# A change to a kernel

A Trainium2 kernel in raw Bass. Each change is traced through the code before it is run; then its result is given, and at the end why.

## The inputs

From the reference program:

~~~python
D_MODEL = 1024
BATCH = 1
SEQ = 1024
DEPTH = 1
N_MIXERS = 2
N_HGRN_LAYERS = (DEPTH + N_MIXERS - 1) // N_MIXERS
N_ATTN_LAYERS = (DEPTH - 1 + N_MIXERS - 1) // N_MIXERS
HGRN_HEAD_DIM = 128
HGRN_HEADS = D_MODEL // HGRN_HEAD_DIM
HGRN_CHUNK = 64
ATTN_HEADS = 16
ATTN_HEAD_DIM = D_MODEL // ATTN_HEADS
DILATED_GROUPS = ((128, 1), (512, 4), (2048, 16))
N_GROUPS = len(DILATED_GROUPS)
ATTN_BLOCK = 128
MLP_HIDDEN = 4 * D_MODEL
NORM_EPS = 1e-6
GRID_W = 64
CTX_LEN = 256
N_FOURIER_GROUPS = 4
FOURIER_GROUP_DIM = 128
FOURIER_WIDTH = N_FOURIER_GROUPS * FOURIER_GROUP_DIM
NA_HEADS = 8
HEAD_DIM = 64
NA_WIDTH = NA_HEADS * HEAD_DIM
IN_WIDTH = FOURIER_WIDTH + 3 * NA_WIDTH
WIN_ROWS = 8
WIN_COLS = 16
N_BRANCHES = 2
D_FF = 4 * D_MODEL
ROPE_THETA = 10000.0
N_MOD = 6
_drawn_inputs = setup_inputs
def setup_inputs(seed=0):
    out = dict(first_inputs(seed))
    for name, value in second_inputs(seed + 1).items():
        if name != "x":
            out[name + "_2"] = value
    return out
def setup_inputs(seed=0):
    import zlib
    import numpy as np
    out = dict(_drawn_inputs(seed))
    spreads = {}
    factors = {'norm_mix': 3.234,
     'norm_mlp': 3.302,
     'norm_final': 3.012,
     'hgrn_out_norm': 4.915,
     'norm1_g_2': 8.0,
     'norm2_g_2': 10.05,
     'q_norm_g_2': 8.0,
     'k_norm_g_2': 8.0,
     'rpb_2': 8.0}
    for name, (base, spread) in spreads.items():
        noise = np.random.default_rng([zlib.crc32(name.encode()), seed]).standard_normal(out[name].shape)
        drawn = base * np.exp(spread * noise) if base else spread * noise
        out[name] = __import__('jax').numpy.asarray(drawn.astype(out[name].dtype))
    for name, factor in factors.items():
        out[name] = (out[name] * factor).astype(out[name].dtype)
    return out
~~~

## The kernel

This version passes the check below. Parts that the changes do not touch are left out, as marked.

~~~python
from contextlib import ExitStack
import numpy as np
import concourse.bass as bass
from concourse import mybir
F = mybir.dt.float32
R = mybir.dt.float32r
U8 = mybir.dt.uint8
ALU = mybir.AluOpType
ACT = mybir.ActivationFunctionType
AX = mybir.AxisListType.X
P = 128
T = 1024
EPS = 1e-6
NEG = -1.0e30
# ... lines 15 to 23 left out
    def tick(self, key, by=1):
        self.counted[key] = self.counted.get(key, 0) + by
        return self.handle, by
    def at(self, key):
        return self, 0 if self.value is None else self.value[key]
    def upto(self, number):
        return self, 0 if self.value is None else max(v for k, v in self.value.items() if k[0] <= number)
# ... lines 31 to 45 left out
    def then_inc(self, *a):
        return self
# ... lines 48 to 53 left out
    def wait_ge(self, *ats):
        for sem, value in ats:
            if value > self.known.get(sem.name, 0):
                self.known[sem.name] = value
                self.e.wait_ge(sem.handle, value)
def build(nc, xT, vecs, w_in, w_out, m_w1, m_w2, ctxT, c_d, w_ada, w_in2, gains, biasE, biasM, w_gate, w_fo, w_ao,
          w_o2, m2_w1, m2_w1T, m2_w2, ident_d, masks_d, rope_d, dft_d, cd_d, out):
    with ExitStack() as ctx:
# ... lines 62 to 66 left out
        SA = WSA + 32768
        CA = SA + 65536
        def at(name, shape, dt, off):
            return nc.alloc_sbuf_tensor_at(name, shape, dt, offset=off)
# ... lines 71 to 102 left out
        psum = [ctx.enter_context(nc.psum_tensor(f"ps{i}", [P, 1024], F)) for i in range(4)]
# ... lines 104 to 111 left out
        Qb, Kb = [sa("q0", 2), sa("q1", 4)], [sa("k0", 5), sa("k1", 7)]
# ... lines 113 to 125 left out
        pair_raw = [at(f"pair{i}", [P, 2048], F, o) for i, o in enumerate((WRA, WSA))]
# ... lines 127 to 134 left out
        S_ = lambda i: SA + 4096 * i
# ... lines 136 to 162 left out
        kcT = at("kcT", [P, 4, 256], F, R1A + 24576)
# ... lines 164 to 171 left out
        Z = [[[sa(f"Z{z}{a}{b}", (8, 12)[z] + 2 * a + b, R) for b in range(2)] for a in range(2)]
# ... lines 173 to 176 left out
        mid_z = [at(f"mid{b}", [P, 4], R, spare + 3072 + 32 * b) for b in range(2)]
# ... lines 178 to 180 left out
        be = [at(f"be{i}", [P, 14, 64], F, aA + 3584 * i) for i in range(2)]
        bm = [at(f"bm{i}", [P, 9, 64], F, aA + 7168 + 2304 * i) for i in range(2)]
        pr = [at(f"pr{i}", [P, 896], F, o) for i, o in enumerate((spare, aA + 11776, SA + 4096, SA + 2 * 4096))]
        pt = [[at(f"pt{i}{x}", [P, 896], F, o) for x, o in enumerate(of)]
              for i, of in enumerate(((S_(14), S_(14) + 3584), (S_(0), S_(3))))]
        qTs, kTs = (qT, at("qT1", [P, 2, T], F, S_(8))), (kT, at("kT1", [P, 2, T], F, S_(10)))
# ... lines 187 to 219 left out
        for half in range(2):
# ... lines 221 to 287 left out
        S = Sems()
# ... lines 289 to 307 left out
        ADA = [("vector", 0, 0), *(("row", 0, j) for j in range(16)), ("vector", 0, 0), *(("row", 0, j) for j in range(16, 48)),
               ("vector", 1, 0), *(("row", 1, j) for j in range(16)), *(("shift", 0, j) for j in range(32))]
# ... lines 310 to 314 left out
        def window(i):
            half, c, j = i // 16, i // 8 % 2, ORDER[i % 8]
            mid = 2 <= j <= 5
            return half, c, j, mid, (2 * j - 4 if mid else 0 if j < 2 else 8), 576 if mid else 512
# ... lines 319 to 338 left out
        def gproduct_full(s):
            b, key = PS["gproduct", s]
            return S("ps_full", b).at(key)
# ... lines 342 to 350 left out
        def g4(t):
            return t[:].rearrange("p (g n) -> p g n", g=4)
        def frequencies(Y, of, par, j):
            v = Y[:].rearrange("p g (n two) -> p g n two", two=2)[:, :, :, par]
            if j == 0:
                return [(v[:, :, 0:256], g4(of))]
            if par:
                return [(v[:, :, 511:255:-1], g4(of))]
            return [(v[:, :, 256], g4(of)[:, :, 0]), (v[:, :, 511:256:-1], g4(of)[:, :, 1:])]
# ... lines 360 to 379 left out
        def full_at(name, part=0):
            b, occ = PS[name]
            return S("ps_full", b).at((occ, part))
# ... lines 383 to 390 left out
        def weight_full(n):
# ... lines 392 to 394 left out
            return S("ps_full", b).at(key)
        def product_full(s):
            b, key = PS["product", s]
            return S("ps_full", b).at(key)
# ... lines 399 to 459 left out
        def tensor_program(pe):
# ... lines 461 to 481 left out
            def full(i, b, occ, part=0):
                i.then_inc(*S("ps_full", b).tick((occ, part)))
# ... lines 484 to 617 left out
            def sums(name, stat, a, acc_t, last_t, n=T, ring="all"):
# ... lines 619 to 624 left out
                for p, c in enumerate(parts):
                    pe.wait_ge(sq_of(stat).at((stat, 7, p, a)))
                    e.matmul(psum[b][:, c], ones[:], last_t[:, c], start=False, stop=True).then_inc(
                        *S("ps_full", b).tick((occ, p)))
# ... lines 629 to 652 left out
            for p, c in enumerate(HALF):
                e.matmul(psum[b][:, c], ones[:], t1[:, c], start=True, stop=True).then_inc(*S("ps_full", b).tick((occ, p)))
            first_part((6, 7), first[1:])
            steps = {}
            def level(h, lev):
# ... lines 658 to 663 left out
                if lev < 2:
                    pe.wait_ge(S("k0").at(h), S("q0").at(h))
# ... lines 666 to 684 left out
            def tail(h, phase):
# ... lines 686 to 704 left out
                else:
                    for p, c in enumerate(HALF):
# ... lines 707 to 709 left out
                        e.matmul(psum[b][:, c], onesR[:], sq_l[:, c], start=False, stop=True).then_inc(
                            *S("ps_full", b).tick((occ, p)))
# ... lines 712 to 772 left out
            def product(s):
                x, q = SEQ[s]
                early = q % 16 < 2
                if x == 1:
                    PS["pair", q] = q % 2, filled[q % 2]
                    filled[q % 2] += 1
                    if early:
                        empty(*PS["pair", q])
# ... lines 781 to 799 left out
                b, occ = PS["other" if x == 2 else "pair", q]
# ... lines 801 to 813 left out
                i.then_inc(*S("ps_full", b).tick(key))
# ... lines 815 to 821 left out
            def final_sums(hf):
# ... lines 823 to 825 left out
                for a in range(2):
                    pe.wait_ge(sum_of(5, a).at((5, n)))
                    e.matmul(psum[b][:, HALF[a]], ones[:], facc[a][:, HALF[hf]], start=True, stop=True).then_inc(
                        *S("ps_full", b).tick((occ, a)))
            def stream(j):
                for i, x in enumerate(SX):
# ... lines 832 to 854 left out
                    for g in range(8 * i, 8 * i + together):
# ... lines 856 to 863 left out
                            sums("ctx_norm", 4, 0, cacc, csq, 256, ring="ctx")
                        for n in range(3):
                            ready(g, n)
                            mk = [(m, k) for m in range(4) for k in range(2)]
                            for m, k in sorted(mk, key=lambda t: t[1]) if n < 2 else mk:
                                a, b = parts(g, m, k)[n]
                                done = n == 2 and k == 1
                                last = done and g % 8 == 7
                                ins = e.matmul(o(m), a, b, start=not cont and g == 8 * i and n == 0 and k == 0, stop=last,
                                               skip_group_check=cont)
                                if last or done and m == 3:
                                    ins.then_inc(*S("ps_full", banks[m // 2]).tick(
                                        (PS[stream_bank(j, x, m)][1], 10 * g + m % 2)))
                    if together < 8:
                        for m in range(4):
                            if m == 1 and not j:
                                final_sums(1)
                            for g in range(8 * i + together, 8 * i + 8):
                                for n in range(3):
                                    ready(g, n)
                                    for k in range(2):
                                        a, b = parts(g, m, k)[n]
                                        last = g % 8 == 7 and n == 2 and k == 1
                                        ins = e.matmul(o(m), a, b, start=False, stop=last, skip_group_check=True)
                            ins.then_inc(*S("ps_full", banks[m // 2]).tick((PS[stream_bank(j, x, m)][1], 10 * g + m % 2)))
            last_proj(0, HO)
            mlp(0)
            run(tm("ctx_v0", HC, 2, ring="ctx"))
            final_sums(0)
            rings["all"][1] = 2
            run(tm("ctx_v1", HC, 2))
            run(tm("ctx_k0", HC, 2))
            run(tm("ctx_k1", HC, 2))
            def turn(name, src, nt, at_):
                b, occ = take((name, "T"))
                empty(b, occ)
                pe.wait_ge(at_)
                for cb in range(2):
                    for t in range(nt):
                        i = e.transpose(psum[b][:, 128 * (cb * nt + t):128 * (cb * nt + t) + 128],
                                        src[:, 256 * t + 128 * cb:256 * t + 128 * cb + 128], ident[:])
                full(i, b, occ)
            run(tm("u0", H2, low_last=True))
            g = tm("u1", H2)
            for _ in range(16):
                next(g)
            turn("ctx_k0", ck[0][0], 2, S("heads").at((0, 0)))
            turn("ctx_k1", ck[1][0], 2, S("heads").at((0, 1)))
            run(g)
            def dft():
                wp = {}
                for par in range(2):
                    for cs in range(2):
                        n, wh, wl = weight(("dft", par, cs), 4)
                        b, occ = take(("dft", par, cs))
                        WL[n] = b, (occ, 0)
                        wp[par, cs] = n, wh, wl, b, occ
                for g0 in (0, 2):
                    for (par, cs), (n, wh, wl, b, occ) in wp.items():
                        if g0 == 0:
                            empty(b, occ)
                        pe.wait_ge(S("w_hi").at(n), S("u_hi").at((128 * g0, par)), S("u_lo").at((128 * g0, par)))
                        for g in (g0, g0 + 1):
                            o = psum[b][:, 256 * g:256 * g + 256]
                            gs = slice(128 * g, 128 * g + 128)
                            for k in range(4):
                                e.matmul(o, U[par][0][:, k, gs], wh[:, k, :], start=k == 0, stop=False)
                                pe.wait_ge(lo_of(n))
                                e.matmul(o, U[par][0][:, k, gs], wl[:, k, :], start=False, stop=False)
                                i = e.matmul(o, U[par][1][:, k, gs], wh[:, k, :], start=False, stop=k == 3)
                        if g0 == 2:
                            full(i, b, occ)
            def channels(par, j):
# ... lines 937 to 943 stand in the diff
                    for cs in range(2):
                        m = CD[j + 1 if cs else 0]
                        pe.wait_ge(out_at(("dft", par, cs), 0))
                        if j == 1 and par == 0:
                            pe.wait_ge(S("mid_hi").at(1), S("mid_lo").at(1))
                        e.matmul(o, m[0], z[cs][0][:, gs], start=cs == 0, stop=False)
                        e.matmul(o, m[1], z[cs][0][:, gs], start=False, stop=False)
                        pe.wait_ge(out_at(("dft", par, cs), 1))
                        i = e.matmul(o, m[0], z[cs][1][:, gs], start=False, stop=cs == 1)
                full(i, b, occ)
            dft()
            for par, j in CHAN:
                channels(par, j)
            def gate_product(s):
                x, q = SEQG[s]
                if x == 1:
                    PS["gpair", q] = q % 2, filled[q % 2]
                    filled[q % 2] += 1
                    if q < 2:
                        empty(*PS["gpair", q])
                    else:
                        pe.wait_ge(S("gate_copy").at(GSTEP[4, q - 2]))
                elif x == 5 and q >= 2:
                    pe.wait_ge(S("gc_sum").at(4 * (q - 2) + 3))
                elif x == 2:
                    PS["gother", q] = 2, filled[2]
                    filled[2] += 1
                    if q < 2:
                        empty(*PS["gother", q])
                    else:
                        pe.wait_ge(S("gc_sum").at(4 * (q - 2)))
                elif x in (6, 7, 4):
                    pe.wait_ge(S("gate_copy").at(GSTEP[{6: 1, 7: 6, 4: 7}[x], q]))
                elif x == 3:
                    pe.wait_ge(S("gc_sum").at(4 * q + 1))
                b, occ = PS["gother" if x == 2 else "gpair", q]
                c = HALF[q % 2] if x == 2 else HALF[int(x in (3, 5))]
                o, first = psum[b][:, c], x in (1, 2, 5)
                key = occ, (1, 5, 6, 7, 4, 3).index(x) if x != 2 else 0
                PS["gproduct", s] = b, key
                h, l = (t[gring(s)][:].rearrange("p (k m) -> p k m", k=4) for t in (Ah, Al))
                of = gate_block(x) if x < 4 else [(Th[x][:, k, :], Tl[x][:, k, :]) for k in range(4)]
                pe.wait_ge(S("a_part_hi").at((1, s)), S("a_part_lo").at((1, s)))
                if x > 3:
                    pe.wait_ge(S("t_hi").at((5, 6, 7, 4).index(x)), S("t_lo").at((5, 6, 7, 4).index(x)))
                for k, (bh, bl) in enumerate(of):
                    e.matmul(o, h[:, k, :], bh, start=first and k == 0, stop=False, skip_group_check=not first)
                    e.matmul(o, l[:, k, :], bh, start=False, stop=False, skip_group_check=not first)
                    i = e.matmul(o, h[:, k, :], bl, start=False, stop=k == 3, skip_group_check=not first)
                i.then_inc(*S("ps_full", b).tick(key))
            for s in range(NG):
                gate_product(s)
            rings["all"][1] = 3
            def qk(i):
                half, c, j, mid, r0, L = window(i)
                occs = []
                for x in range(2):
                    PS["qk", i, x] = x, filled[x]
                    occs.append(filled[x])
                    empty(x, filled[x])
                    filled[x] += 1
                k0, na = 64 * r0, 320 if mid else 256
                pe.wait_ge(out_at(((half, ("q", 1)), "T")), out_at(((half, ("k", 1)), "T")), S("kcT").at(0))
# ... lines 1007 to 1018 stand in the diff
                PS["tr", i, x] = b, occ
                empty(b, occ)
                filled[b] += 1
                ps, p_ = psum[b], pr[(2 * i + x) % 4]
                pe.wait_ge(S("soft_norm").at((i, x)))
                for n in range(4):
                    o = e.transpose(ps[:, 128 * n:128 * n + 128], p_[:, 256 + 128 * n:384 + 128 * n], ident[:])
                full(o, b, occ, 0)
# ... lines 1027 to 1033 stand in the diff
                half, c, j, mid, r0, L = window(i)
                t0, p_, V_ = r0 // 2, pt[i % 2], Vxs[half]
                if i:
                    pe.wait_ge(S("o_free").at(i - 1))
                else:
                    empty(3, filled[3])
                pe.wait_ge(out_at(("tr", i, 0)), out_at(("tr", i, 1)), out_at(((half, "v"), 1)), S("vc").at(0))
                O = lambda x: psum[3][64 * x:64 * x + 64, 0:128]
                hs = lambda x: slice(64 * (2 * c + x), 64 * (2 * c + x) + 64)
                for n in range(4):
                    for x in range(2):
                        e.matmul(O(x), V_[:, t0 + n, hs(x)], p_[x][:, 128 * n:128 * n + 128], start=n == 0, stop=False)
                for n in range(2):
                    for x in range(2):
                        o = e.matmul(O(x), vc[:, n, 256 * half + 64 * (2 * c + x):256 * half + 64 * (2 * c + x) + 64],
                                     p_[x][:, 512 + 128 * n:640 + 128 * n], start=False, stop=n == 1 and not mid)
                if mid:
                    for x in range(2):
                        o = e.matmul(O(x), V_[:, t0 + 4, hs(x)], p_[x][:, 768:896], start=False, stop=True)
                o.then_inc(*S("o_full").tick(i))
            fo_w = [None]
            def fo_piece(p):
                i, late = divmod(p, 2)
                m, hf = divmod(i, 2)
                if i % 4 == 0 and not late:
                    fo_w[0] = weight(("w_fo", m), 4)
                n, wh, wl = fo_w[0]
                t, c, ms = psum[3][:, 512:1024], HALF[hf], slice(128 * (m % 2), 128 * (m % 2) + 128)
                if not late:
                    if i:
                        pe.wait_ge(S("fo_free").at(i - 1))
                    else:
                        empty(3, filled[3])
                    pe.wait_ge(S("w_hi").at(n), lo_of(n))
                for k in ((2, 3) if late else (0, 1)):
                    pe.wait_ge(S("fy_hi").at(k), S("fy_lo").at(k))
                    e.matmul(t, wh[:, k, ms], Yh[:, k, c], start=k == 0, stop=False)
                    e.matmul(t, wl[:, k, ms], Yh[:, k, c], start=False, stop=False)
                    x = e.matmul(t, wh[:, k, ms], Yl[:, k, c], start=False, stop=k == 3)
                if late:
                    x.then_inc(*S("fo_full").tick(i))
                    GL[n] = i
            for half in range(2):
                nm = lambda x: (half, x)
                late = None
                for which in ("q", "k", "v"):
                    g = tm(nm(which), H2)
                    for s in range(2):
                        if (half, which) == (0, "q"):
                            pe.wait_ge(S("gate_copy").at(GSTEP[4, 6 + s]), S("gc_sum").at(4 * (6 + s) + 3))
                        for n in range(16):
                            next(g)
                            if (half, which, s, n) == (1, "v", 1, 3):
                                qk(0)
                        if late:
                            turn(nm(late), a2, 4, S("heads").at((half + 1, "qk".index(late[0]), late[1])))
                        late = (which, s) if which != "v" else None
            for i in range(1, NP):
                qk(i)
                tr(i - 1, 0)
                if i >= FO:
                    fo_piece(i - FO)
                tr(i - 1, 1)
                if i > 1:
                    pv(i - 2)
            rings["all"][1] = 3
            OA = Operand(8, yah, yal, (), on_dve)
            OA.hi_at = lambda k, hf=1: S("ya_hi").at(k)
            OA.lo_at = lambda k: S("ya_lo").at(k)
            w = weight(("w_ao", 0), 4)
            ao = [take(("ao", m)) for m in range(2)]
            for b, occ in ao:
                WL[w[0]] = b, (occ, 0)
# ... lines 1107 to 1154 left out
        def sync_program(sp):
# ... lines 1156 to 1363 left out
            e.dma_start(kcT[:], kc_d).then_inc(*S("kcT").tick(0, 16))
# ... lines 1365 to 1367 left out
            def load_bias(pair, tables, name, of):
                for x in range(2):
                    e.dma_start(tables[x][:], of[2 * pair + x]).then_inc(*S(name).tick(pair, 16))
# ... lines 1371 to 1373 left out
            for half in range(2):
                for which in ("q", "k", "v"):
                    feed(upto(((half, which), 1)))
                if half == 0:
                    load_bias(0, be, "be", biasE)
                    load_bias(0, bm, "bm", biasM)
            sp.wait_ge(full_at(((1, "v"), 1)), S("y_out").at(0))
            e.dma_start(Yb[:], y_d).then_inc(*S("y_in").tick(0, 16))
            for i in range(1, NP + 1):
                pair = (i - 1) // 8 + 1
                if i % 8 == 4 and pair < 4:
                    sp.wait_ge(S("soft_max").at((i - 1, 1)))
                    load_bias(pair, be, "be", biasE)
                if i % 8 == 0 and pair < 4:
                    sp.wait_ge(S("soft_max").at((i - 1, 1)))
                    load_bias(pair, bm, "bm", biasM)
# ... lines 1390 to 1411 left out
        def scalar_program(act):
# ... lines 1413 to 1476 left out
            for kind, h, i in MIX:
# ... lines 1478 to 1515 left out
                elif kind == "level" and i:
# ... lines 1517 to 1524 left out
                    act.wait_ge(S("k0").at(h))
# ... lines 1526 to 1775 left out
            for a in range(3):
                e.activation(CD[a][0], cdr[:, a, :], ACT.Copy).then_inc(*S("cd_hi").tick(a))
# ... lines 1778 to 1804 left out
            def dft_hi(par, cs):
                name, z = ("dft", par, cs), Z[par][cs][0]
                feed(upto(name))
                act.wait_ge(full_at(name))
                if par:
                    act.wait_ge(S("u_lo").at((256, 1)), S("u_hi").at((256, 1)), S("cd_lo").at(2))
                of = tile(name)
                if par == 0 and cs == 1:
                    e.activation(mid_z[0][:], g4(of)[:, :, 0], ACT.Copy).then_inc(*S("mid_hi").tick(0))
                    e.activation(g4(z)[:, :, 1:], g4(of)[:, :, 1:], ACT.Copy).then_inc(*freed(name, 0))
                else:
                    e.activation(z[:], of[:], ACT.Copy).then_inc(*freed(name, 0))
            act.wait_ge(S("kc_out").at(0), S("vc_out").at(0), S("heads").at((0, 1)), S("cd_lo").at(2))
# ... lines 1818 to 1823 left out
            e.activation(g4(Z[0][0][0])[:, :, 0], mid_z[0][:].bitcast(F), ACT.Copy).then_inc(*S("mid_hi").tick(1))
# ... lines 1825 to 1862 left out
            def soft(i, x):
                L, z = window(i)[-1], 32 + 8 * ((2 * i + x) % 4)
                col_ = lambda c: small[:, z + c:z + c + 1]
                p_, ps = pr[(2 * i + x) % 4], psum[x]
                act.wait_ge(S("soft_max").at((i, x)))
                e.activation(p_[:, 0:256], ps[:, 768:1024], ACT.Exp, bias=col_(2),
                             accum_out=col_(4)).then_inc(*freed(("qk", i, x)))
# ... lines 1870 to 1904 left out
            for half in range(2):
                late = None
                for which in ("q", "k", "v"):
                    for s in range(2):
                        if s and (half, which) != (1, "v"):
                            feed(upto(((half, which), 1)))
                        if late:
# ... lines 1912 to 1915 left out
                            e.activation({"q": qTs, "k": kTs}[lw][half][:, :, tc], p3, ACT.Copy).then_inc(*freed(name))
# ... lines 1917 to 1927 left out
                        key = (half + 1, "qk".index(which), s)
                        if key > (1, 0, 0):
                            h_, w_, s_ = last_key
                            act.wait_ge(full_at(((h_ - 1, ("qk"[w_], s_)), "T")))
# ... lines 1932 to 1980 left out
        def vector_program(dve):
# ... lines 1982 to 2047 left out
            def modulation(u):
# ... lines 2049 to 2055 left out
                if kind == "row":
# ... lines 2057 to 2063 left out
            for kind, h, i in MIX:
# ... lines 2065 to 2068 left out
                elif kind == "f_end":
# ... lines 2070 to 2077 left out
                    e.scalar_tensor_tensor(Kb[0][:], Kb[0][:], oml[:, h:h + 1], rstd1[:], ALU.mult, ALU.mult).then_inc(
                        *S("k0").tick(h))
# ... lines 2080 to 2493 left out
            for a in range(3):
                dve.wait_ge(S("cd_hi").at(a), S("cdr").at(0))
                e.tensor_tensor(CD[a][1], cdr[:, a, :], CD[a][0].bitcast(F), ALU.subtract).then_inc(*S("cd_lo").tick(a))
# ... lines 2497 to 2509 left out
            def dft_lo(par, cs):
                name, z = ("dft", par, cs), Z[par][cs]
# ... lines 2512 to 2514 left out
                if par == 0 and cs == 1:
                    dve.wait_ge(S("mid_hi").at(0))
                    e.tensor_tensor(mid_z[1][:], g4(of)[:, :, 0], mid_z[0][:].bitcast(F), ALU.subtract).then_inc(
                        *S("mid_lo").tick(0))
                    e.tensor_tensor(g4(z[1])[:, :, 1:], g4(of)[:, :, 1:], g4(z[0])[:, :, 1:].bitcast(F),
# ... lines 2520 to 2527 left out
            e.tensor_copy(g4(Z[0][0][1])[:, :, 0], mid_z[1][:].bitcast(F)).then_inc(*S("mid_lo").tick(1))
# ... lines 2529 to 2534 left out
                        dve.wait_ge(S("a_part_hi").at((1, GSTEP[5, q - 1])), S("a_part_lo").at((1, GSTEP[5, q - 1])),
                                    S("ga_sum").at(GSTEP[6, q - 1]))
                    else:
                        dve.wait_ge(full_at(("dft", 0, 1)))
                    i = e.tensor_tensor(Xs[:], r[:, 1024:1536], r[:, 1536:2048], ALU.add)
                elif x == 6:
                    dve.wait_ge(S("ga_sum").at(GSTEP[5, q]))
                    if q:
                        dve.wait_ge(S("a_part_hi").at((1, GSTEP[6, q - 1])), S("a_part_lo").at((1, GSTEP[6, q - 1])),
                                    S("ga_sum").at(GSTEP[4, q - 1]))
                    i = e.tensor_tensor(Ys[:], Xs[:], r[:, 0:512], ALU.subtract)
                elif x == 7:
                    dve.wait_ge(S("ga_sum").at(GSTEP[5, q]))
                    i = e.tensor_tensor(r[:, 1024:1536], r[:, 0:512], r[:, 1024:1536], ALU.subtract)
                elif x == 4:
                    dve.wait_ge(S("a_part_hi").at((1, GSTEP[2, q])), S("a_part_lo").at((1, GSTEP[2, q])), S("ga_sum").at(GSTEP[6, q]))
                    i = e.tensor_tensor(r[:, 512:1024], r[:, 512:1024], Ys[:], ALU.subtract)
                else:
                    return
                i.then_inc(*S("ga_sum").tick(s))
            def ga_part(s):
                x, q = SEQG[s]
                dve.wait_ge(S("a_part_hi").at((1, s)), gring_free(s), gpiece_at(x, q))
                e.tensor_tensor(Al[gring(s)][:], gpiece(x, q), Ah[gring(s)][:].bitcast(F), ALU.subtract).then_inc(
                    *S("a_part_lo").tick((1, s)))
            def gate_sum(s):
                x, q = SEQG[s]
                if x not in (2, 7, 3):
                    return
                n, t, hf = GOUT[x]
                dve.wait_ge(gproduct_full(s), S("gate_copy").at(GSTEP[{2: 1, 7: 7, 3: 6}[x], q]))
                if q >= 2:
                    dve.wait_ge(S("moved", n + 4 * (q % 2)).at((2, q - 1)))
                ps = psum[2][:, HALF[q % 2]] if x == 2 else psum[q % 2][:, HALF[1]]
                e.tensor_tensor(gst[q % 2][n][:], {2: p1b, 7: gvb, 3: gwb[q % 2]}[x][:], ps, ALU.add).then_inc(
                    *S("gc_sum").tick(4 * q + n))
            ga_sum(1)
            ga_part(0)
            ga_sum(2)
            ga_part(1)
            ga_part(2)
            dve.wait_ge(S("t_low").at(0))
            t_sum(7, 0, Tr[7][:], block(Hh, 4, 1), block(Hh, 0, 1), ALU.subtract)
            t_sum(7, 9, Tr[7][:], Tr[7][:], Tlow[:], ALU.add)
            for n in range(NG + 1):
                if n + 4 < NG:
                    ga_sum(n + 4)
                if n:
                    gate_sum(n - 1)
                if n + 3 < NG:
                    ga_part(n + 3)
                if n == 0:
                    t_lo(7)
                elif n == 1:
                    dve.wait_ge(full_at(("chan", 0, 1)))
                    t_sum(4, 0, Tr[4][:], block(Hh, 4, 0), Th[6][:].bitcast(F), ALU.subtract)
                elif n == 2:
                    t_sum(4, 1, Tr[4][:], Tr[4][:], Tl[6][:].bitcast(F), ALU.subtract)
                elif n == 3:
                    t_sum(4, 9, Tr[4][:], Tr[4][:], block(Hl, 4, 0), ALU.add)
                elif n == 4:
                    t_lo(4)
                if n == NG - 2:
                    feed(G0 + 2)
            feed(G0 + 4)
            def soft(i, x):
                half, c, j, mid, r0, L = window(i)
                z, pair = 32 + 8 * ((2 * i + x) % 4), 2 * half + c
                col_ = lambda c: small[:, z + c:z + c + 1]
                p_, ps = pr[(2 * i + x) % 4], psum[x]
                i0 = r0 - 2 * j + 6
                bias = (bm[x][:] if mid else be[x][:, i0:i0 + 8, :]).rearrange("p a b -> p (a b)")
                dve.wait_ge(full_at(("qk", i, x)))
# ... lines 2608 to 2614 stand in the diff
                    dve.wait_ge(full_at(((1, ("k", 1)), "T")))
                e.tensor_tensor_reduce(p_[:, 256:256 + L], ps[:, 768 - L:768], bias, 1.0, col_(0), ALU.add, ALU.max,
                                       col_(1)).then_inc(*S("loc_max").tick((i, x)))
                dve.wait_ge(S("loc_max").at((i, x)))
                e.tensor_scalar(col_(2), col_(1), -1.0, None, ALU.mult).then_inc(*S("soft_max").tick((i, x)))
            def norm(i, x):
                L, z = window(i)[-1], 32 + 8 * ((2 * i + x) % 4)
                col_ = lambda c: small[:, z + c:z + c + 1]
                p_ = pr[(2 * i + x) % 4]
                dve.wait_ge(S("soft_exp").at((i, x)))
                e.tensor_tensor(col_(5), col_(3), col_(4), ALU.add).then_inc(*S("soft_sum").tick((i, x)))
                dve.wait_ge(S("soft_sum").at((i, x)))
                e.reciprocal(col_(6), col_(5)).then_inc(*S("soft_rcp").tick((i, x)))
                dve.wait_ge(S("soft_rcp").at((i, x)))
                e.tensor_scalar(p_[:, 0:L + 256], p_[:, 0:L + 256], col_(6), None, ALU.mult).then_inc(
                    *S("soft_norm").tick((i, x)))
            def turned(i):
                dve.wait_ge(full_at(("tr", i, 1), 0))
                if i > 1:
                    dve.wait_ge(S("o_full").at(i - 2))
                else:
                    dve.wait_ge(*gates_out())
                e.tensor_copy(pt[i % 2][1][:, 0:512], psum[2][:, 0:512]).then_inc(*freed(("tr", i, 1)))
            def fy_lo(k):
                dve.wait_ge(S("fy_hi").at(k))
                e.tensor_tensor(Yl[:, k, :], Yb[:, k, :], Yh[:, k, :].bitcast(F), ALU.subtract).then_inc(
                    *S("fy_lo").tick(k))
            def weights_between(i):
                if i in (8, 9):
                    feed(upto(((1, "v"), 1)) - 9 + i)
                elif i in (14, 22, 30):
                    feed(upto(("w_fo", (i - 14) // 4)))
            for half in range(2):
                for which in ("q", "k", "v"):
                    for s in range(2):
                        if s and (half, which) != (1, "v"):
                            feed(upto(((half, which), 1)))
                        if which == "v":
                            continue
                        key = (half + 1, "qk".index(which), s)
                        name = (half, which), s
                        i = head_norm(key, name, a1, a2, 4, "qk".index(which), tile(name))
                        op(key, 1, i)
                        v4 = lambda t: t[:].rearrange("p (t h c) -> p t h c", t=4, c=64)
                        tab = lambda j: rope[:, j, 4 * s:4 * s + 4, :][:, :, None, :].broadcast_to([P, 4, 4, 64])
                        dve.wait_ge(S("rope").at(0))
                        e.tensor_tensor(v4(a2), v4(a1), tab(0), ALU.mult).then_inc(*S("h_op").tick((*key, 2)))
                        for n in range(4):
                            ax, hf = n // 2, n % 2
                            o = slice(32 * ax + 16 * hf, 32 * ax + 16 * hf + 16)
                            w_ = slice(32 * ax + 16 - 16 * hf, 32 * ax + 32 - 16 * hf)
                            e.tensor_tensor(v4(a3)[:, :, :, o], v4(a1)[:, :, :, w_], tab(1)[:, :, :, o],
                                            ALU.mult).then_inc(*S("h_op").tick((*key, 3 + n)))
                        dve.wait_ge(S("h_op").at((*key, 6)))
                        e.tensor_tensor(a2[:], a2[:], a3[:], ALU.add).then_inc(*S("heads").tick(key))
                        dve.wait_ge(S("heads").at(key))
            for i in range(NP):
                if i:
                    norm(i - 1, 1)
                soft(i, 0)
                soft(i, 1)
                if i:
                    turned(i - 1)
                norm(i, 0)
                if 3 <= i <= 6:
                    fy_lo(i - 3)
                weights_between(i - 1)
            norm(NP - 1, 1)
            def y_lo(k):
                dve.wait_ge(S("ya_hi").at(k), S("fo_full").at(15))
                e.tensor_tensor(yal[:, k, :], ya[:, k, :], yah[:, k, :].bitcast(F), ALU.subtract).then_inc(
                    *S("ya_lo").tick(k))
            turned(NP - 1)
# ... lines 2688 to 2710 left out
        def gpsimd_program(pool):
# ... lines 2712 to 2723 left out
            def ada_load(u):
                kind, w, j = ADA[u]
                if kind == "vector":
                    e.dma_start(cvec[mod_stage(u)], c_d[w]).then_inc(*S("c").tick(VECTOR[u], 16))
                    return
                pool.wait_ge(S("ada").at(u - 2 if u > 1 else 0))
                e.dma_start(mod_place(u), w_ada[j] if kind == "row" else m2_w1T[j]).then_inc(*S("ada_raw", u % 2).tick(u, 16))
            pool.wait_ge(sq_of(1).at((1, 7, 1, 0)), H1.lo_at(7))
            ada_load(0)
            for kind, h, i in MIX:
                if kind == "mod":
                    for u in {0: (1,), 16: ()}.get(h, (h + 1,)):
                        ada_load(u)
                elif kind == "level" and i:
                    lev, m = i, (1 << i) >> 1
                    ik, nb = (lev - 1) % 2, T // (2 * m)
                    t_in = Pt[:] if lev == 1 else Tb[:, 1024 - 4 * nb:1024 - 2 * nb]
                    t2_ = t_in.rearrange("p (b two) -> p b two", two=2)
                    v = lambda t: t[:].rearrange("p (b two m) -> p b two m", two=2, m=m)
                    pool.wait_ge(S("k0").at(h))
                    if lev > 1:
                        pool.wait_ge(S("k_mul").at((h, lev - 1)), S("k_copy").at((h, lev - 1)))
                        pool.wait_ge(S("t_mul").at((h, lev - 1)), full_at(("level", h, lev - 1)))
                    else:
                        pool.wait_ge(S("P").at(h))
                        if h:
                            pool.wait_ge(full_at(("tail", h - 1, 0)))
                    e.tensor_tensor(v(Kb[1 - ik])[:, :, 0, :], v(Kb[ik])[:, :, 0, :],
                                    t2_[:, :, 1:2].broadcast_to([P, nb, m]), ALU.mult).then_inc(*S("k_mul").tick((h, lev)))
                    if lev == 1 and h:
                        pool.wait_ge(S("q_mul").at((h - 1, 7)), S("k_mul").at((h - 1, 7)), S("t_mul").at((h - 1, 7)))
                    if lev == 7 and h:
                        pool.wait_ge(out_at(("tail", h - 1, 1)))
                    t_out = tot[:] if lev == 7 else Tb[:, 1024 - 2 * nb:1024 - nb]
                    e.tensor_tensor(t_out, t2_[:, :, 0], t2_[:, :, 1], ALU.mult).then_inc(*S("t_mul").tick((h, lev)))
                elif kind == "split" and h % 2:
                    pool.wait_ge(HO.hi_at(h), full_at(("g", 7)), S("o").at((h, 1)))
                    e.tensor_tensor(Hl[:, h, :], R1[:, h, :], Hh[:, h, :].bitcast(F), ALU.subtract).then_inc(
                        *S("lo", "p").tick((2, h, 0)))
            def final_add(n):
                hf = final_tile(n)[1]
                pool.wait_ge(sq_of(5).at((5, n, 1)))
                if n not in (1, 5):
                    pool.wait_ge(sum_of(5, 1).at((5, 3 if n == 12 else n - 1)))
                to = facc[1][:, HALF[hf]]
                e.tensor_tensor(to, to, ftmp[1][:], ALU.add).then_inc(*sum_of(5, 1).tick((5, n)))
            pool.wait_ge(full_at(("mlp_norm", 0), 1))
            ada_load(17)
            pool.wait_ge(S("xs_out").at(0), S("lo", "v").at(b_lo(0, 3, 3)))
            for u in range(18, 50):
                ada_load(u)
            pool.wait_ge(S("ada").at(49))
            ada_load(50)
            for u in range(51, 67):
                ada_load(u)
            pool.wait_ge(S("c_scaled").at(63))
            for u in (67, 68):
                ada_load(u)
            for g in range(4, 56):
                for u in (SHIFTS[g] + 2,) if g in SHIFTS else ():
                    if u < NU:
                        ada_load(u)
                if FINAL_AT.get(g, 0) not in FIRST:
                    final_add(FINAL_AT[g])
                for k in CTX_AT.get(g, ()):
                    if not 1 <= k < 7:
                        continue
                    pool.wait_ge(sq_of(4).at((4, k, 0, 0)))
                    if k > 1:
                        pool.wait_ge(sum_of(4).at((4, k - 1)))
                    e.tensor_tensor(cacc[:], cacc[:], csq[:], ALU.add).then_inc(*sum_of(4).tick((4, k)))
            norm_lo(HC, hcT, True, 256)
            for n in range(12, 16):
# ... lines 2797 to 2809 stand in the diff
        for sem in S.all.values():
            sem.freeze()
            sem.handle = ctx.enter_context(nc.semaphore("s_" + sem.name))
        block = ctx.enter_context(nc.Block())
        @block.tensor
        def _(e):
            tensor_program(Engine(e))
        @block.sync
        def _(e):
            sync_program(Engine(e))
        @block.scalar
        def _(e):
            scalar_program(Engine(e))
        @block.vector
        def _(e):
            vector_program(Engine(e))
        @block.gpsimd
        def _(e):
            gpsimd_program(Engine(e))
def layout(inputs):
    c = np.ascontiguousarray
    f = np.float32
    i = inputs
    def fm(a):
        return c(np.asarray(a).T.reshape(8, 128, -1))
    def pk(a):
        return np.asarray(a).reshape(-1, 128).T
    vecs = c(np.concatenate([pk(i[n]) for n in (
        "norm_mix", "norm_mlp", "norm_final", "hgrn_lower_bound", "hgrn_out_norm", "norm1_g_2", "norm2_g_2",
        "b_ada_2")], axis=1))
    gains = c(np.broadcast_to(np.concatenate([i["q_norm_g_2"][0], i["k_norm_g_2"][0]]), (128, 128)))
    rpb = np.asarray(i["rpb_2"])[0]
    cq, ck = np.arange(64)[:, None], np.arange(64)[None, :]
    start = np.clip(cq - 8, 0, 48)
    inside = (ck >= start) & (ck < start + 16)
    idx = np.clip(ck - cq + 15, 0, 30)
    toe = np.where(inside[None, None], rpb[:, :, idx], f(NEG)).transpose(0, 2, 1, 3)
    edge = np.full((8, 128, 14, 64), NEG, f)
    edge[:, :64] = toe[:, :, 1:15]
    edge[:, 64:] = toe[:, :, 0:14]
    mid = np.full((8, 128, 9, 64), NEG, f)
    mid[:, :64, 0:8] = toe[:, :, 3:11]
    mid[:, 64:, 1:9] = toe[:, :, 3:11]
    s, t = np.arange(128)[:, None], np.arange(128)[None, :]
    masks = [s == t]
    for lev in range(7):
        m = 1 << lev
        masks.append((s // (2 * m) == t // (2 * m)) & (s // m % 2 == 0) & (t // m % 2 == 1))
    masks = np.stack(masks[:6], 1).reshape(4, 32, 6, 4, 32)
    masks = c(np.concatenate([masks[b, :, :, b] for b in range(4)]).astype(f))
    tok = np.arange(1024)
    inv = f(10000.0) ** (-np.arange(0, 32, 2, dtype=f) / f(32))
    ang = np.stack([(tok // 64).astype(f)[:, None] * inv, (tok % 64).astype(f)[:, None] * inv], 1)
    cos, sin = np.cos(ang).astype(f), np.sin(ang).astype(f)
    rope = np.stack([np.stack([cos, cos], 2), np.stack([-sin, sin], 2)], 0)
    rope = c(rope.reshape(2, 8, 128, 64).transpose(2, 0, 1, 3))
    n = np.arange(512)
    dft = np.empty((2, 2, 512, 256))
    for par in range(2):
        a = 2 * np.pi * (n[:, None] * (2 * n[None, :256] + par) % 1024) / 1024
        dft[par] = np.cos(a), np.sin(a)
    dft[0, 1, :, 0] = 1 - 2 * (n % 2)
    d = np.arange(128)
    a = 2 * np.pi * (d[:, None] * d[None, :] % 128) / 128
    g = 1.0 / np.sqrt(1024 * 128)
    cd = np.stack([np.cos(a) * g, -np.sin(a) * g, np.sin(a) * g], 1)
    return {
        "xT": fm(i["x"][0]), "vecs": vecs, "w_in": c(i["hgrn_w_in"][0]), "w_out": c(i["hgrn_w_out"][0]),
        "m_w1": c(i["mlp_w1"][0]), "m_w2": c(i["mlp_w2"][0]), "ctxT": fm(i["ctx_2"][0]),
        "c_d": c(np.broadcast_to(np.stack([i["c_2"].reshape(1, 1024), i["c_ctx_2"].reshape(1, 1024)]), (2, 128, 1024))),
        "w_ada": c(np.asarray(i["w_ada_2"][0]).T.reshape(48, 128, 1024)),
        "w_in2": c(i["w_in_2"][0]), "gains": gains, "biasE": c(edge), "biasM": c(mid),
        "w_gate": c(i["w_branch_gate_2"][0]), "w_fo": c(i["w_fourier_out_2"][0]), "w_ao": c(i["w_attn_out_2"][0]),
# ... lines 2883 to 2899 left out
~~~

## The check

Each version is built for the chip and then run in the instruction-level simulator with its race detector on. The run must end, and the outputs must be finite and agree with the reference within bounds. A version can fail by a data race, a semaphore race, a deadlock, NaN or inf, wrong values, a read of memory that it has not written, or a refusal by the build. The simulator fills memory that was never written with NaN and refuses most reads of bytes that still belong to an earlier tile.

## Change 1, to the kernel above

~~~diff
--- before.py
+++ after.py
@@ -937,7 +937,7 @@
                 b, occ = take(("chan", par, j))
                 empty(b, occ)
                 z = Z[par]
-                pe.wait_ge(S("cd_hi").at(2), S("cd_lo").at(2), S("z_zero").at(1))
+                pe.wait_ge(S("cd_hi").at(2), S("cd_lo").at(2), S("zeros").at(1))
                 for g in range(4):
                     o = psum[b][:, 256 * g:256 * g + 256]
                     gs = slice(256 * g, 256 * g + 256)
@@ -1007,12 +1007,13 @@
                 row = lambda x: slice(64 * x, 64 * x + 64)
                 q, k = lambda x: qTs[half][row(x), c, 128 * j:128 * j + 128], lambda x: kTs[half][row(x), c]
                 for x in range(2):
-                    e.matmul(psum[x][:, 512 - na:512], q(x), kTs[half][row(x), c, k0:k0 + na], start=True, stop=True)
+                    e.matmul(psum[x][:, 768:1024], q(x), kcT[row(x), 2 * half + c, :], start=True, stop=True).then_inc(
+                        *S("ps_full", x).tick((occs[x], 0)))
                 for x in range(2):
                     e.matmul(psum[x][:, 512:768], q(x), kTs[half][row(x), c, k0 + na:k0 + na + 256], start=True, stop=True)
                 for x in range(2):
-                    e.matmul(psum[x][:, 768:1024], q(x), kcT[row(x), 2 * half + c, :], start=True, stop=True).then_inc(
-                        *S("ps_full", x).tick((occs[x], 0)))
+                    e.matmul(psum[x][:, 512 - na:512], q(x), kTs[half][row(x), c, k0:k0 + na], start=True,
+                             stop=True).then_inc(*S("ps_full", x).tick((occs[x], 1)))
             def tr(i, x):
                 half, c, j, mid, r0, L = window(i)
                 b, occ = 2, filled[2]
@@ -1027,7 +1028,7 @@
                 for n in range(2):
                     o = e.transpose(ps[:, 512 + 128 * n:640 + 128 * n], p_[:, 128 * n:128 * n + 128], ident[:])
                 if mid:
-                    pe.wait_ge(S("pr_zero").at((2 * i + x) % 4))
+                    pe.wait_ge(S("zeros").at(2 + (2 * i + x) % 4))
                     o = e.transpose(ps[:, 768:896], p_[:, 768:896], ident[:])
                 full(o, b, occ, 1)
             def pv(i):
@@ -2608,7 +2609,7 @@
                 if i >= 2:
                     dve.wait_ge(S("soft_norm").at((i - 2, x)))
                 e.tensor_reduce(col_(0), ps[:, 768:1024], AX, ALU.max).then_inc(*S("ctx_max").tick((i, x)))
-                dve.wait_ge(S("ctx_max").at((i, x)), S("bm" if mid else "be").at(pair))
+                dve.wait_ge(full_at(("qk", i, x), 1), S("ctx_max").at((i, x)), S("bm" if mid else "be").at(pair))
                 if i >= 2:
                     dve.wait_ge(full_at(("tr", i - 2, x), 1))
                 else:
@@ -2797,13 +2798,13 @@
                 final_add(n)
             pool.wait_ge(S("xs").at(7))
             for b in range(2):
-                e.memset(g4(Z[0][1][b])[:, :, 0].bitcast(F), 0.0).then_inc(*S("z_zero").tick(b))
+                e.memset(g4(Z[0][1][b])[:, :, 0].bitcast(F), 0.0).then_inc(*S("zeros").tick(b))
             block = lambda t, rows, tokens: t[:, rows:rows + 4, HALF[tokens]].bitcast(F)
             pool.wait_ge(full_at(("dft", 1, 1)), H2.lo_at(7))
             e.tensor_tensor(Tlow[:], block(Hl, 4, 1), block(Hl, 0, 1), ALU.subtract).then_inc(*S("t_low").tick(0))
             pool.wait_ge(gproduct_full(NG - 1), S("gc_sum").at(28), full_at(((1, ("k", 1)), "T")))
             for n in range(4):
-                e.memset(pr[n][:, 832:896], 0.0).then_inc(*S("pr_zero").tick(n))
+                e.memset(pr[n][:, 832:896], 0.0).then_inc(*S("zeros").tick(2 + n))
         programs = (tensor_program, sync_program, scalar_program, vector_program, gpsimd_program)
         for program in programs:
             program(Engine(Counting()))
~~~

### Trace

1. The diff, hunk by hunk.
 - `channels`: the PE wait moves from `S("z_zero").at(1)` to `S("zeros").at(1)`.
 - `qk`: three pairs of matmuls into `psum[0]` and `psum[1]` are reordered to context (768:1024), local 512:768, local 512-na:512. `ps_full` gets key (occ, 0) on the context matmul and a new key (occ, 1) on the last one.
 - `tr`: `pr_zero` at n becomes `zeros` at 2+n.
 - `soft` on the vector queue: an added wait `full_at(("qk", i, x), 1)` before the local reduction.
 - gpsimd: the Z memsets tick `zeros` 0 and 1, the `pr` memsets tick `zeros` 2 to 5.

2. Merged semaphore: values. Only the gpsimd program ticks `zeros`: b = 0, 1, then 2 + n for n = 0..3. The keys are distinct integers in issue order, so the running values are 1, 2, 3, 4, 5, 6. `channels` waits for 2 and `tr` waits for 3 to 6. The `freeze` body is left out, but sorted order and tick order agree here.

3. Could a `pr` memset meet the wait for 2 in place of a Z memset? The `pr` memsets sit behind `pool.wait_ge(gproduct_full(NG - 1), S("gc_sum").at(28), ...)`. On the PE, `gate_product(NG - 1)` is issued after `for par, j in CHAN: channels(par, j)`, whose matmuls wait on `zeros`. The PE has therefore passed its wait for 2 before increments 3 to 6 can exist. Within each group the increments come from one engine in the same succession as under the two old names. The merge closes on `gproduct_full(NG - 1)`.

4. Could the wait for 3 + n in `tr` hang? The memsets depend on `gproduct_full(NG - 1)`, `gc_sum` and `full_at(((1, ("k", 1)), "T"))`. All come from PE or vector work ahead of `qk(0)` or `tr(0, ·)`: the last transposing `turn` is issued in the half-loop. No cycle arises, and six ticks meet the largest wait of 6.

5. Reordered matmuls: shapes. For an edge window na = 256: context 768:1024, local 512:768 from k0+256, local 256:512 from k0. For a middle window na = 320: local 192:512 from k0 and 512:768 from k0+320, so 576 columns in all, matching `ps[:, 768 - L:768]` with L = 576. Each matmul stays inside one 2 KiB bank. `psum[x]` is [P, 1024] fp32, so columns 0:512 are its lower bank and 512:1024 its upper bank.

6. Do the `start=True` flags lose data in the new order? The second pair, at 512:768, clears the written-bits of the upper bank after the context result at 768:1024 is in place. The Trainium skill's PSUM page states that `first_mm` clears bits and not data. Nothing accumulates onto 768:1024 afterwards, so the values stand.

7. Local read and key (occ, 1). `dve.wait_ge(full_at(("qk", i, x), 1), ...)` precedes `e.tensor_tensor_reduce(p_[:, 256:256 + L], ps[:, 768 - L:768], ...)`. Key (occ, 1) is ticked by the last matmul into `psum[x]`, and matmuls complete in program order by the TensorE page, so both local pieces have landed. The scalar read of `ps[:, 768:1024]` waits on `soft_max`, which follows. Those readers are covered, and PE refilling waits through `empty`.

8. Context read and key (occ, 0). The vector queue runs `dve.wait_ge(full_at(("qk", i, x)))`, whose default part is 0, then `e.tensor_reduce(col_(0), ps[:, 768:1024], AX, ALU.max)`. Between them stands only, for i >= 2, `S("soft_norm").at((i - 2, x))`, an older vector event. The wait for part 1 comes after the reduction is issued.

9. What may the PE be doing at that moment? With i = 0, x = 0:
 - Context matmul x = 0 writes `psum[0]` columns 768:1024 and ticks (occ, 0).
 - Context matmul x = 1 writes `psum[1]`.
 - Local matmul x = 0 writes `psum[0]` columns 512:768.
 The third has no wait on the vector engine between it and the first. The vector reduction may start as soon as the first completes. Question: do these two touch the same bank? Columns 512:768 and 768:1024 both lie in 512:1024, the upper bank of `psum[0]`, and both accesses span all 128 partitions, hence every quadrant.

10. Is there any order from elsewhere? For i = 1, the vector queue runs `norm(0, 1)` before `soft(1, 0)`; that waits on `soft_exp` of window 0, which says nothing about window 1's local matmul. For a middle trip, i = 10, `turned(9)`, which would imply later PE progress, is issued after both `soft(10, ·)` calls. For i = NP - 1 the order is the same. For x = 1, reached after `soft(i, 0)` has waited for part 1 of `psum[0]`: the last matmul into `psum[0]` is issued after the 512:768 matmul of x = 1, so by program-order completion that one is done. The remaining x = 1 write goes to the lower bank. The exposure is therefore x = 0 in every window.

11. Does disjointness of columns excuse it? The PSUM page says a TensorE write and a VectorE read of one bank and quadrant at once raise `PSUM_COLLISION`, disjoint columns included, and that the guard goes by bank. In the former order the single tick came after the last write to the upper bank; the new early tick removes that order.

12. Weighing. The semaphore merge, the flags, the shapes and the second tick all close. What remains is the vector `tensor_reduce` on `psum[0]` 768:1024 against the PE write at 512:768, unordered in every window and only one short matmul apart, so overlap is likely. The written columns differ, so values would not be the first sign; the forecast is a PSUM bank conflict reported as a data race at the first window.

Verdict before the run: it fails with a data race (chance of passing: 8 in 100).

### Result

The version failed with a data race.

~~~text
PsumBankConflict: PSUM bank conflict (core 0): DVE READ(ps0) and the earlier PE WRITE(ps0) both use PSUM bank 1, partitions 0-31, and nothing orders them: the earlier instruction is PE instruction #9689 and engine DVE is only synchronized with PE instructions through #9687.
Prior Instruction I-11426 :  PE Matmult out=[dt.float32@ps0_set+512:[[1024, 128], [1, 256]]] in=[dt.float32@kT_219_set+256:[[2048, 64], [1, 256]], dt.float32@qT_218_set:[[2048, 64], [1, 128]]] start_tensor_calc=True stop_tensor_calc=True tile_size=(64, 128) tile_position=(0, 0) 
Current Instruction I-26144 : DVE TensorReduce wait:S[s_ps_full_0]>=108 out=[dt.float32@small_74_set+32:[[96, 128], [1, 1]]] in=[dt.float32@ps0_set+768:[[1024, 128], [1, 256]]] op=AluOpType.max axis=AxisListType.X  update:S[s_ctx_max]++1
~~~

## Trying a fix

Steps 8 to 11 found this fault. PE instruction #9687 is the context matmul that ticks `(occs[x], 0)` for x = 0, and #9689 is the unordered write of `ps0` from 512, in bank 1, beside the `TensorReduce` read from 768. The tick must follow the last write to that bank.

~~~diff
--- before.py
+++ after.py
@@ -1008,8 +1008,8 @@
                 q, k = lambda x: qTs[half][row(x), c, 128 * j:128 * j + 128], lambda x: kTs[half][row(x), c]
                 for x in range(2):
-                    e.matmul(psum[x][:, 768:1024], q(x), kcT[row(x), 2 * half + c, :], start=True, stop=True).then_inc(
-                        *S("ps_full", x).tick((occs[x], 0)))
+                    e.matmul(psum[x][:, 768:1024], q(x), kcT[row(x), 2 * half + c, :], start=True, stop=True)
                 for x in range(2):
-                    e.matmul(psum[x][:, 512:768], q(x), kTs[half][row(x), c, k0 + na:k0 + na + 256], start=True, stop=True)
+                    e.matmul(psum[x][:, 512:768], q(x), kTs[half][row(x), c, k0 + na:k0 + na + 256], start=True,
+                             stop=True).then_inc(*S("ps_full", x).tick((occs[x], 0)))
                 for x in range(2):
                     e.matmul(psum[x][:, 512 - na:512], q(x), kTs[half][row(x), c, k0:k0 + na], start=True,
~~~

Part 0 now means that both writes to the upper bank of `psum[x]` are complete, and only the lower bank is still written while the context maximum is read. The read of both banks still waits for part 1. The number and order of ticks on `ps_full` stay as they were, so no new count or deadlock is expected. The remaining risk is a second fault that this early stop hid, perhaps in a left-out line or around `zeros`. Chance of passing: 91 in 100.

The patched version passed the check.

The run confirms that part 0 on the 512:768 matmul orders the context read after both upper-bank writes, with the new matmul order and merged `zeros` kept; the patched version was not run on a chip. This cures the fault and adds no more order than the bank needs. It gives up the overlap of `ctx_max` with the 512:768 matmul, but keeps that with the lower-bank matmul.

## Why change 1 failed

The deciding rule stands in the Trainium skill's PSUM page and in the message: one engine's access to a bank and quadrant must be ordered with another's, even for disjoint columns. In the starting kernel the only tick of `qk` sat on the context matmul, which came after both local matmuls, so the wait for part 0 covered every write to either bank. By that page an overlap on the chip raises `PSUM_COLLISION` and mostly gives the reader wrong data.

The trace in hindsight. Step 9 decided it, with steps 8 and 10 showing that nothing else ordered the read and step 11 that disjoint columns do not excuse it. "at the first window" in step 12 is not proven: the message's operands fit half 0, c = 0, j = 0, k0 = 0, and the `small` offset 32 fits x = 0 of an even window, but `ORDER` is not printed, so window 0 is only likely. Step 2 rested partly on the unprinted `freeze`. The patched version keeps the merged `zeros` semaphore and passes, which agrees with steps 2 to 4.

To carry over. When the matmul that carries a completion tick is moved ahead of others, or the tick is moved to an earlier matmul, list every later matmul into the same PSUM bank and quadrants, not only into the columns read. Check that the reader's wait covers each of them, or that the matmul itself waits for the read.
